# A change to a kernel

A Trainium2 kernel in Tile. Each change is traced through the code before it is run; then its result is given, and at the end why.

## The inputs

From the reference program:

~~~python
D_MODEL = 1024
BATCH = 1
SEQ = 256
DEPTH = 2
GRID_W = 64
CTX_LEN = 256
HEAD_DIM = 64
N_HEADS_A = 8
N_KV_A = 2
N_HEADS_B = 8
N_KV_B = 2
G_A = N_HEADS_A // N_KV_A
G_B = N_HEADS_B // N_KV_B
QA = N_HEADS_A * HEAD_DIM
KVA = N_KV_A * HEAD_DIM
QB = N_HEADS_B * HEAD_DIM
KVB = N_KV_B * HEAD_DIM
IN_PROJ_WIDTH = QA + 2 * KVA + QB + 2 * KVB
IN_SPLITS = (QA, QA + KVA, QA + 2 * KVA, QA + 2 * KVA + QB, QA + 2 * KVA + QB + KVB)
MIX_OUT_WIDTH = QA + QB
WINDOW = 128
Q_BLOCK = 128
ROPE_THETA = 10000.0
ATTN_SCALE = HEAD_DIM ** -0.5
CONV_WIDTH = 3
D_FF = 2816
N_EXPERTS = 8
TOP_K = 2
D_FF_EXPERT = 3584
N_ADA = 6
EPS = 1e-6
N_ATTN_LAYERS = (DEPTH + 1) // 2
N_CONV_LAYERS = DEPTH // 2
kernel_name = 'hybrid_dit_gqa_window_shortconv_moe'
_drawn_inputs = setup_inputs
def setup_inputs(seed: int = 0) -> dict:
    key = jax.random.key(seed)
    ks = jax.random.split(key, 25)
    f32 = jnp.float32
    D = D_MODEL
    NE, NO = N_ATTN_LAYERS, N_CONV_LAYERS
    def nrm(k, shape, scale):
        return jax.random.normal(k, shape, f32) * scale
    return {
        'x': nrm(ks[0], (BATCH, SEQ, D), 1.0),
        'c': nrm(ks[1], (BATCH, D), 1.0),
        'ctx': nrm(ks[2], (BATCH, CTX_LEN, D), 1.0),
        'c_ctx': nrm(ks[3], (D,), 1.0),
        'ada_w': nrm(ks[4], (DEPTH, D, N_ADA * D), 0.5 * D ** -0.5),
        'ada_b': nrm(ks[5], (DEPTH, N_ADA * D), 0.01),
        'norm1_g': 1.0 + nrm(ks[6], (DEPTH, D), 0.05),
        'norm2_g': 1.0 + nrm(ks[7], (DEPTH, D), 0.05),
        'attn_w_in': nrm(ks[8], (NE, D, IN_PROJ_WIDTH), D ** -0.5),
        'attn_w_out': nrm(ks[9], (NE, MIX_OUT_WIDTH, D), MIX_OUT_WIDTH ** -0.5),
        'qnorm_a': 1.0 + nrm(ks[10], (NE, HEAD_DIM), 0.05),
        'knorm_a': 1.0 + nrm(ks[11], (NE, HEAD_DIM), 0.05),
        'qnorm_b': 1.0 + nrm(ks[12], (NE, HEAD_DIM), 0.05),
        'knorm_b': 1.0 + nrm(ks[13], (NE, HEAD_DIM), 0.05),
        'sink_b': nrm(ks[14], (NE, N_HEADS_B), 0.5),
        'ffn_w_gate': nrm(ks[15], (NE, D, D_FF), D ** -0.5),
        'ffn_w_up': nrm(ks[16], (NE, D, D_FF), D ** -0.5),
        'ffn_w_down': nrm(ks[17], (NE, D_FF, D), D_FF ** -0.5),
        'conv_w_in': nrm(ks[18], (NO, D, 3 * D), D ** -0.5),
        'conv_w': nrm(ks[19], (NO, CONV_WIDTH, D), CONV_WIDTH ** -0.5),
        'conv_w_out': nrm(ks[20], (NO, D, D), D ** -0.5),
        'router_w': nrm(ks[21], (NO, D, N_EXPERTS), D ** -0.5),
        'moe_w_gate': nrm(ks[22], (NO, N_EXPERTS, D, D_FF_EXPERT), D ** -0.5),
        'moe_w_up': nrm(ks[23], (NO, N_EXPERTS, D, D_FF_EXPERT), D ** -0.5),
        'moe_w_down': nrm(ks[24], (NO, N_EXPERTS, D_FF_EXPERT, D), D_FF_EXPERT ** -0.5),
    }
def setup_inputs(seed=0):
    import zlib
    import numpy as np
    out = dict(_drawn_inputs(seed))
    spreads = {}
    factors = {'qnorm_a': 8.0, 'knorm_a': 8.0, 'qnorm_b': 8.0, 'knorm_b': 8.0, 'sink_b': 8.0}
    for name, (base, spread) in spreads.items():
        noise = np.random.default_rng([zlib.crc32(name.encode()), seed]).standard_normal(out[name].shape)
        drawn = base * np.exp(spread * noise) if base else spread * noise
        out[name] = jnp.asarray(drawn.astype(out[name].dtype))
    for name, factor in factors.items():
        out[name] = (out[name] * factor).astype(out[name].dtype)
    return out
~~~

## The kernel

This version passes the check below. Parts that the changes do not touch are left out, as marked.

~~~python
from contextlib import ExitStack
import numpy as np
import concourse.bass as bass
import concourse.tile as tile
from concourse import mybir
F32 = mybir.dt.float32
F32R = mybir.dt.float32r
I32 = mybir.dt.int32
AF = mybir.ActivationFunctionType
OP = mybir.AluOpType
AX = mybir.AxisListType
D = 1024
KD = D // 128
S = 256
NT = S // 128
NE = 8
FC = 512
NFC = 3584 // FC
NG = 2816 // 256
EPS = 1e-6
NEG = -1e30
V_C, V_CC, V_N1, V_N2, V_AB, V_CW, V_R = 0, 1, (2, 4), (3, 5), (6, 12), 18, 21
C_TRI, C_M0, C_M1, C_IO, C_COS, C_SIN, C_NSIN, C_LT8, C_END = (0, 128, 256, 384, 512, 576, 640, 704, 768)
def trunk(ctx, tc, i, out, dbg=None):
# ... lines 25 to 27 left out
    def pool(name, bufs, space=None, side="left"):
        kw = {"space": space} if space else {"side": side}
        return tc.tile_pool(name=name, bufs=bufs, reuse_waits="tile", **kw)
    PS = bass.MemoryType.PSUM
    const = ctx.enter_context(pool("const", 1))
    small = ctx.enter_context(pool("small", 2))
    raw1 = ctx.enter_context(pool("raw1", 5))
    cur = {}
    def acc():
        return cur["acc"].tile([128, 512], F32, name="acc")
    def pm():
        return cur["pm"].tile([128, 512], F32, name="pm")
    def dump(name, ap):
        if name in dbg:
            sp.dma_start(dbg[name], ap)
    raws = [(raw1, 5)]
    turn = [0]
    def load(src, n=2048):
        order = [p for p, b in raws for _ in range(b)]
        p = order[turn[0] % len(order)]
        turn[0] += 1
        t = p.tile([128, 2048], F32, name="raw")
        sp.dma_start(t[:, :n], src)
        return t
    def parts(r, p):
        hi = p.tile([128, 1024], F32R, name="hi")
        lo = p.tile([128, 1024], F32R, name="lo")
        act.activation(hi, r, AF.Copy)
        dve.tensor_sub(lo, r, hi.bitcast(F32))
        return hi, lo
# ... lines 58 to 70 left out
    LEAD = 7
    FIRST = 4 + 3 * NG + 16
    extra = {}
    ready, at, used = {}, [0, None], [0]
    def feed(upto):
        while at[0] <= min(upto, 2 * len(order) - 1):
            u, h = divmod(at[0], 2)
            if h == 0:
                if u in extra:
                    at[1] = extra.pop(u)()
                    sp.dma_start(at[1], order[u])
                else:
                    at[1] = load(order[u])
            ready[at[0]] = parts(at[1][:, h * 1024:(h + 1) * 1024], cur["early"] if at[0] < 4 else cur["split"])
            at[0] += 1
    def take(lead=LEAD):
        feed(used[0] + lead)
        used[0] += 1
        return ready.pop(used[0] - 1)
    vec = const.tile([128, 29, 8], F32, name="vec")
    cid = const.tile([128, 130], F32, name="cid")
    cst = const.tile([128, C_END], F32, name="cst")
    x = const.tile([128, NT, D], F32, name="x")
    ident, sel = cid[:, 0:128], cid[:, 128:130]
    iota = cst[:, C_IO:C_IO + 128]
    epsd = const.tile([128, 1], F32, name="epsd")
    eps64 = const.tile([128, 1], F32, name="eps64")
    one = const.tile([128, 1], F32, name="one")
    spad = const.tile([128, KD, 32], F32, name="spad")
    ada = [const.tile([128, 6, KD, 2], F32, name=f"ada{l}") for l in range(2)]
    amod = {(l, n): const.tile([128, KD, 2], F32, name=f"amod{l}{n}") for l in range(2) for n in range(2)}
    def modulate(l, n, ks=slice(0, KD)):
        w = ks.stop - ks.start
        g = vec[:, (V_N1 if n == 0 else V_N2)[l], ks]
        r = 1 if l else 2
        dve.scalar_tensor_tensor(amod[l, n][:, ks, 0:r], ada[l][:, 3 * n + 1, ks, 0:r], 1.0,
                                 g[:, :, None].to_broadcast([128, w, r]), op0=OP.add, op1=OP.mult)
    pending = [(8 + 4 * (w - 2) + j, 0, w, j) for w in range(2, 6) for j in range(4)]
    pending += [(24 + 4 * w + j, 1, w, j) for w in range(6) for j in range(4)]
    def ada_sum(raw, ps):
        raw = raw.rearrange("p (k c) -> p k c", k=KD)
        for h in range(2):
            for q in range(4):
                kk = h * 4 + q
                pe.matmul(ps[q * 32:(q + 1) * 32, 0:256], spad[:, kk, :], raw[:, kk, :],
                          start=(h == 0), stop=(h == 1), tile_position=(0, q * 32))
    def ada_copy(ps):
        sb = small.tile([128, 256], F32, name="adasb")
        act.copy(sb, ps[:, 0:256])
        return sb
    def ada_turn(ps, sb):
        for m in range(2):
            pe.matmul(ps[:, 2 * m:2 * m + 2], sb[:, m * 128:(m + 1) * 128], sel, start=True, stop=True)
    def ada_add(ps, l, ws, k0):
        if len(ws) == 2:
            dst, bias = ada[l][:, ws[0]:ws[1] + 1, k0, :], vec[:, V_AB[l] + ws[0]:V_AB[l] + ws[1] + 1, k0]
        else:
            dst, bias = ada[l][:, ws[0], k0:k0 + 2, :], vec[:, V_AB[l] + ws[0], k0:k0 + 2]
        dve.tensor_add(dst, ps[:, 0:4].rearrange("p (m r) -> p m r", m=2), bias[:, :, None].to_broadcast([128, 2, 2]))
    class Unit:
        def __init__(self, n=0):
            self.idx, self.l, self.w, self.j = pending.pop(n)
            self.raw = load(i["ada_w"][self.idx])
        def sum(self, ps):
            self.ps = ps
            ada_sum(self.raw, ps)
        def copy(self):
            self.sb = ada_copy(self.ps)
        def turn(self):
            ada_turn(self.ps, self.sb)
        def finish(self):
            self.turn()
            self.add()
        def add(self):
            ada_add(self.ps, self.l, (self.w,), 2 * self.j)
            if self.j == 3 and self.w in (1, 4):
                modulate(self.l, (self.w - 1) // 3)
    quick = {}
    def ada_vector():
        idx, l, w, j = pending.pop(0)
        raw = load(i["ada_w"][idx]).rearrange("p (k c) -> p k c", k=KD)
        if j == 0:
            quick["a"] = ph.tile([128, 4, 256], F32, name="adav", bufs=1)
        a = quick["a"][:, j]
        dve.tensor_scalar(a, raw[:, 0], spad[:, 0, 0:1], None, op0=OP.mult)
        for k in range(1, KD):
            dve.scalar_tensor_tensor(a, raw[:, k], spad[:, k, 0:1], a, op0=OP.mult, op1=OP.add)
        quick["n"] = (l, w, j + 1)
    def ada_vector_turn():
        l, w, n = quick["n"]
        ps = pm()
        for m in range(2 * n):
            c = slice((m % 2) * 128, (m % 2) * 128 + 128)
            pe.matmul(ps[:, m:m + 1], quick["a"][:, m // 2, c], one, start=True, stop=True)
        dve.tensor_add(ada[l][:, w, 0:2 * n, 0], ps[:, 0:2 * n], vec[:, V_AB[l] + w, 0:2 * n])
        if w in (1, 4):
            modulate(l, (w - 1) // 3)
    def gate_rows(l, w, hs=(0, 1), g=None):
        g = g or cur["gate"].tile([128, D], F32, name="g")
        for h in hs:
            ps = pm()
            for k in range(4):
                pe.transpose(ps[:, k * 128:(k + 1) * 128],
                             ada[l][:, w, 4 * h + k, 0:1].to_broadcast([128, 128]), ident)
            act.copy(g[:, h * 512:(h + 1) * 512], ps)
        return g
    def root(st, ss):
        if ss.shape[1] == 2:
            dve.tensor_add(ss[:, 0:1], ss[:, 0:1], ss[:, 1:2])
        act.activation(st, ss[:, 0:1], AF.Sqrt, bias=epsd, scale=1.0 / D)
        dve.reciprocal(st, st)
    def halves(w):
        return [[p[:, 512 * h:512 * h + 512] for h in range(2)] for p in w]
    def mac(ps, hh, hl, wh, wl, first, last):
        for j, p in enumerate(ps):
            pe.matmul(p, hh, wh[j], start=first, stop=False)
        for j, p in enumerate(ps):
            pe.matmul(p, hh, wl[j], start=False, stop=False)
        for j, p in enumerate(ps):
            pe.matmul(p, hl, wh[j], start=False, stop=last)
# ... lines 191 to 195 left out
    xT = pX.enter_context(pool("xt", 1)).tile([128, KD, 512], F32, name="xT")
    vv = att.tile([128, 4, 256], F32, name="vv")
    rows = att.tile([128, 264], F32, name="rows")
    T1 = att.tile([128, NT, 4, 2, 32], F32, name="T1")
    T2 = att.tile([128, NT, 4, 2, 32], F32, name="T2")
    rq = att.tile([128, NT, 16], F32, name="rq")
    nsk = att.tile([128, 8], F32, name="nsk")
# ... lines 203 to 206 left out
    pa2 = pA2.enter_context(pool("pa2", 2))
    cur["acc"] = pP.enter_context(pool("accA", 6, PS))
    cur["pm"] = pP.enter_context(pool("pmA", 2, PS))
    hh = pa.tile([128, KD, S], F32R, name="hh")
    hl = pa.tile([128, KD, S], F32R, name="hl")
    qh_ = pa.tile([128, KD, 1024], F32R, name="qh_")
    ql_ = pa.tile([128, KD, 1024], F32R, name="ql_")
    class Row:
        pass
    def fetch(s, t):
        if s:
            r = pa2.tile([128, D], F32, name="xh")
            sp.dma_start(r, i["ctx"][t * 128:(t + 1) * 128, :])
            return r
        sp.dma_start(x[:, t], i["x"][t * 128:(t + 1) * 128, :])
        return x[:, t]
    def normed(src, s):
        dst = src if s else pa2.tile([128, D], F32, name="xh")
        ss = small.tile([128, 2], F32, name="ss")
        for h in range(2):
            c = slice(512 * h, 512 * h + 512)
            act.activation(xT[:, 2 * h:2 * h + 2, 256:512], src[:, c].rearrange("p (a b) -> p a b", a=2), AF.Square,
                           accum_out=ss[:, h:h + 1])
        st = small.tile([128, 1], F32, name="st")
        root(st, ss)
        dve.tensor_scalar(dst, src, st, None, op0=OP.mult)
        return dst
    def turned_rows(xh, s, t, g, ps):
        for k in range(4):
            kk = 4 * g + k
            pe.transpose(ps[:, k * 128:(k + 1) * 128], xh[:, kk * 128:(kk + 1) * 128], ident)
        dst = xT[:, 4 * g:4 * g + 4, s * 256 + t * 128:s * 256 + t * 128 + 128]
        (act.copy if t else dve.tensor_copy)(dst, ps.rearrange("p (k c) -> p k c", k=4))
    def modulated(k, s):
        c = slice(s * 256, (s + 1) * 256)
        full = pa2.tile([128, 256], F32, name="full")
        if s:
            dh, dl = (pa2.tile([128, 256], F32R, name=n, bufs=4) for n in ("ch", "cl"))
        else:
            dh, dl = hh[:, k], hl[:, k]
        a, b = amod[0, 0][:, k, s:s + 1], ada[0][:, 0, k, s:s + 1]
        act.activation(dh, xT[:, k, c], AF.Identity, scale=a, bias=b)
        dve.tensor_scalar(full, xT[:, k, c], a, b, op0=OP.mult, op1=OP.add)
        dve.tensor_sub(dl, full, dh.bitcast(F32))
        return dh, dl
    def w_in_parts(k, raw):
        kvh, kvl = (pa2.tile([128, 512], F32R, name=n, bufs=4) for n in ("kvh", "kvl"))
        act.activation(kvh, raw[:, 1024:1536], AF.Copy)
        act.activation(qh_[:, k], raw[:, 0:1024], AF.Copy)
        dve.tensor_sub(kvl, raw[:, 1024:1536], kvh.bitcast(F32))
        dve.tensor_sub(ql_[:, k], raw[:, 0:1024], qh_[:, k].bitcast(F32))
        return kvh, kvl
# ... lines 259 to 270 left out
    warm = small.tile([128, 1], F32, name="warm", bufs=1)
    act.activation(warm, epsd, AF.Sqrt)
    kvacc = [acc() for _ in range(2)]
    q0 = [acc() for _ in range(2)]
    kvacc += [acc() for _ in range(2)]
    hc, kv = {}, {}
    class Shift:
        def __init__(self, k, ps):
            self.k, self.ps = k, ps
            ada_sum(ada_raw[k], self.ps)
            self.sb = ada_copy(self.ps)
        def finish(self):
            ada_turn(self.ps, self.sb)
            ada_add(self.ps, 0, (0, 1), self.k)
            modulate(0, 0, slice(self.k, self.k + 1))
            modulated(self.k, 0)
    def keys(k, t):
        if t < 2:
            c = slice(t * 128, (t + 1) * 128)
            a, b = hh[:, k, c], hl[:, k, c]
        else:
            c = slice((t - 2) * 128, (t - 1) * 128)
            a, b = (p[:, c] for p in hc[k])
        mac([kvacc[t]], a, b, [kv[k][0]], [kv[k][1]], k == 0, k == KD - 1)
    def queries(ps, k, t, g=slice(0, 2)):
        c = slice(t * 128, (t + 1) * 128)
        w = [h[g] for h in halves((qh_[:, k], ql_[:, k]))]
        mac(ps, hh[:, k, c], hl[:, k, c], *w, k == 0, k == KD - 1)
    xh = [normed(src[0, t], 0) for t in range(NT)]
    step = Shift(0, kvacc[2])
    for g in range(2):
        for t in range(NT):
            turned_rows(xh[t], 0, t, g, pm())
        if g == 0:
            step.finish()
    kv[0] = w_in_parts(0, in_raw[0])
    step = Shift(1, kvacc[3])
    LAG = 2
    for k in range(KD):
# ... lines 310 to 319 left out
        if k == 0:
            src.update({(1, t): fetch(1, t) for t in range(NT)})
            step.finish()
        keys(k, 0)
        if k == KD - 1:
# ... lines 325 to 336 left out
        if k + 2 < KD:
            step.finish()
        if k >= LAG:
            keys(k - LAG, 3)
# ... lines 341 to 356 left out
    def rope(dst, src, t, g, n, tmp):
        t1 = T1[:, t, g].rearrange("p g e c -> p g (e c)")
        dve.tensor_mul(dst, src, t1[:, :, None, :].to_broadcast([128, *n, 64]))
        for e in range(2):
            dve.tensor_mul(tmp[:, :, :, e * 32:(e + 1) * 32], src[:, :, :, (1 - e) * 32:(2 - e) * 32],
                           T2[:, t, g, e][:, :, None, :].to_broadcast([128, *n, 32]))
        dve.tensor_add(dst, dst, tmp)
    pB = ExitStack()
    pb = pB.enter_context(pool("pb", 1))
    sqs = [hk.tile([128, 1024], F32, name="sq")] * 2
    qf = {(0, 1): xT[:, 4], (1, 0): xT[:, 6], (1, 1): xT[:, 7]}
    kTh = pb.tile([128, 4, 512], F32R, name="kTh")
    kTl = pb.tile([128, 4, 512], F32R, name="kTl")
    qT = {0: pb.tile([128, 16, 128], F32R, name="qT0")}
    class Keys:
        def __init__(self, s):
            self.s = s
            self.psum = kvacc[2 * s:2 * s + 2]
            self.sq = hk.tile([128, 2, 4, 64], F32, name="kj", bufs=2)
            for m in range(2):
                act.activation(self.sq[:, m].rearrange("p h c -> p (h c)"), self.psum[m][:, 0:256], AF.Square)
        def sums(self):
            self.ss = hk.tile([128, 8], F32, name="kss", bufs=2)
            dve.reduce_sum(self.ss, self.sq.rearrange("p m h c -> p (m h) c"), axis=AX.X)
            act.activation(self.ss, self.ss, AF.Sqrt, bias=epsd, scale=1.0 / 64)
        def values(self):
            for m in range(2):
                act.copy(vv[:, 2 - 2 * self.s + m], self.psum[m][:, 256:512])
        def heads(self):
            dve.reciprocal(self.ss, self.ss)
            kn = hk.tile([128, 2, 4, 64], F32, name="kn")
            tmp = hk.tile([128, 4, 64], F32, name="kt")
# ... lines 389 to 403 left out
        def turn(self, m, banks):
            kc = 2 - 2 * self.s + m
            for e, dst in enumerate((kTh, kTl)):
                for h in range(4):
                    pe.transpose(banks[e][:, h * 128:(h + 1) * 128],
                                 self.ks[:, e, 4 * m + h].rearrange("p d c -> p (d c)"), ident)
                (dve.tensor_copy if e else act.copy)(dst[:, :, kc * 128:(kc + 1) * 128],
                                                     banks[e].rearrange("p (k c) -> p k c", k=4))
    def query_squares(srcs, t, g0=0):
        for g, src in enumerate(srcs, g0):
            act.activation(sqs[t][:, 512 * g:512 * g + 512], src, AF.Square)
    def query_sums(t, g):
        dve.reduce_sum(rq[:, t, 8 * g:8 * g + 8], sqs[t][:, 512 * g:512 * g + 512].rearrange("p (h c) -> p h c", c=64),
                       axis=AX.X)
    def query_root(t):
        act.activation(rq[:, t], rq[:, t], AF.Sqrt, bias=eps64, scale=1.0)
        dve.reciprocal(rq[:, t], rq[:, t])
    class Heads:
        def __init__(self, src, t, g):
            self.t, self.g = t, g
            self.src = src.rearrange("p (h c) -> p h c", c=64)
            self.qr = pb.tile([128, 8, 64], F32, name="qr")
            self.tmp = pb.tile([128, 8, 64], F32, name="qj")
            self.qs = pb.tile([128, 8, 2, 64], F32R, name="qs")
        def half(self, e):
            dve.tensor_mul(self.tmp[:, :, e * 32:(e + 1) * 32], self.src[:, :, (1 - e) * 32:(2 - e) * 32],
                           T2[:, self.t, self.g, e][:, None, :].to_broadcast([128, 8, 32]))
        def begin(self):
            t1 = T1[:, self.t, self.g].rearrange("p e c -> p (e c)")
            dve.tensor_mul(self.qr, self.src, t1[:, None, :].to_broadcast([128, 8, 64]))
            self.half(0)
        def add(self):
            self.half(1)
            dve.tensor_add(self.qr, self.qr, self.tmp)
        def high(self):
            act.copy(self.qs[:, :, 0], self.qr)
        def low(self):
            dve.tensor_sub(self.qs[:, :, 1], self.qr, self.qs[:, :, 0].bitcast(F32))
        def turn(self, a, ps):
            for j in range(4):
                pe.transpose(ps[:, j * 128:(j + 1) * 128],
                             self.qs[:, 4 * a + j].rearrange("p e c -> p (e c)").bitcast(F32), ident)
        def store(self, a, ps, copy):
            copy(qT[self.t][:, 8 * self.g + 4 * a:8 * self.g + 4 * a + 4], ps.rearrange("p (k c) -> p k c", k=4))
# ... lines 448 to 493 left out
    oTh, oTl = (ot.tile([128, KD, S], F32R, name=n) for n in ("oTh", "oTl"))
    cur["early"] = pD.enter_context(pool("early", 4, side="right"))
    pb2 = pC.enter_context(pool("pb2", 4, side="right"))
    qT[1] = pB.enter_context(pool("pb3", 1)).tile([128, 16, 128], F32R, name="qT1")
    cur["acc"] = ctx.enter_context(pool("acc", 4, PS))
    ptp = pP.enter_context(pool("pt", 2, PS))
    oop = pP.enter_context(pool("oo", 1, PS))
    cur["pm"] = pP.enter_context(pool("ad", 1, PS))
    mask = pb2.tile([128, NT, 128], F32R, name="mask", bufs=1)
    idr = pb2.tile([128, 128], F32R, name="idr", bufs=1)
    class Pair:
        oacc = {}
        def __init__(self, t, j):
            self.t, self.j, self.kv = t, j, j // 2
        def scores(self):
            self.banks = [acc() for _ in range(2)]
            t = self.t
            for e, ps in enumerate(self.banks):
                q = qT[t][:, 2 * self.j + e]
                pe.matmul(ps, q, kTh[:, self.kv, :], start=True, stop=False)
                if self.j >= 4:
                    mk = slice(384, 512) if t == 0 else slice(256, 384)
                    pe.matmul(ps[:, mk], idr, mask[:, t], start=False, stop=False)
                pe.matmul(ps, q, kTl[:, self.kv, :], start=False, stop=True)
        def most(self):
            t, j = self.t, self.j
            self.mx = pb2.tile([128, 2], F32, name="mx")
            for e, ps in enumerate(self.banks):
                dve.reduce_max(self.mx[:, e:e + 1], ps, axis=AX.X)
            dve.scalar_tensor_tensor(self.mx, self.mx, -1.0, rq[:, t, 2 * j:2 * j + 2], op0=OP.mult, op1=OP.mult)
            if j >= 4:
                sk = nsk[:, 2 * j - 8:2 * j - 6]
                dve.tensor_tensor(self.mx, self.mx, sk, op=OP.min)
                self.ex = pb2.tile([128, 2], F32, name="ex")
                dve.tensor_sub(self.ex, self.mx, sk)
        def weights(self):
            t, j = self.t, self.j
            self.den = pb2.tile([128, 2], F32, name="den")
            self.p = []
            if j >= 4:
                act.activation(self.ex, self.ex, AF.Exp)
            for e in range(2):
                p = pb2.tile([128, 512], F32, name="p", bufs=6)
                act.activation(p, self.banks[e], AF.Exp, bias=self.mx[:, e:e + 1],
                               scale=rq[:, t, 2 * j + e:2 * j + e + 1], accum_out=self.den[:, e:e + 1])
                self.p.append(p)
        def normalise(self):
            if self.j >= 4:
                dve.tensor_add(self.den, self.den, self.ex)
            dve.reciprocal(self.den, self.den)
            for e in range(2):
                dve.tensor_scalar(self.p[e], self.p[e], self.den[:, e:e + 1], None, op0=OP.mult)
        def turn(self):
            self.tp = [ptp.tile([128, 512], F32, name="pt") for _ in range(2)]
            for e in range(2):
                for kc in range(4):
                    pe.transpose(self.tp[e][:, kc * 128:(kc + 1) * 128], self.p[e][:, kc * 128:(kc + 1) * 128], ident)
        def turned(self):
            self.pts = [pb2.tile([128, 512], F32, name="pt") for _ in range(2)]
            for e in range(2):
                act.copy(self.pts[e], self.tp[e])
        def values(self):
            t, j = self.t, self.j
            if j % 4 == 0:
                Pair.oacc[t, j // 4] = oop.tile([128, 512], F32, name="oo")
            ob = Pair.oacc[t, j // 4]
            c = slice((j % 4) * 128, (j % 4) * 128 + 128)
            for kc in range(4):
                for e in range(2):
                    pe.matmul(ob[64 * e:64 * e + 64, c], vv[:, kc, self.kv * 64:self.kv * 64 + 64],
                              self.pts[e][:, kc * 128:(kc + 1) * 128], start=(kc == 0), stop=(kc == 3),
                              tile_position=(0, 64 * e))
        def finish(self):
            if self.j % 4 == 3:
                t, j = self.t, self.j
                ks, c = slice(j - 3, j + 1), slice(t * 128, (t + 1) * 128)
                v = Pair.oacc[t, j // 4].rearrange("p (k c) -> p k c", k=4)
                act.copy(oTh[:, ks, c], v)
                dve.tensor_sub(oTl[:, ks, c], v, oTh[:, ks, c].bitcast(F32))
    def out_step(t, ws, ks):
        c = slice(t * 128, (t + 1) * 128)
        for k in ks:
            mac(mix[t], oTh[:, k, c], oTl[:, k, c], *halves(ws[k]), k == 0, k == KD - 1)
    pairs = [Pair(t, j) for t in range(NT) for j in range(8)]
    NP = len(pairs)
    later = {0: (0, 1), 4: (1, 0), 8: (1, 1)}
    stored, units = [], []
    done = []
    for n in range(NP + 3):
        unit = Unit() if n < NP else None
        units.append(unit)
        new = n // 4 * 4 if n // 4 * 4 in later else None
        for f in stored:
            f()
        stored = []
        if n >= 4:
            pairs[n - 4].finish()
        for u in done:
            u.add()
# ... lines 593 to 606 left out
        if unit:
            unit.sum(pm() if n > 1 else ptp.tile([128, 512], F32, name="pt"))
# ... lines 609 to 624 left out
        if new is not None and n >= new + 2:
            a = n - new - 2
            ps = ptp.tile([128, 512], F32, name="pt")
            more.turn(a, ps)
            stored.append(lambda a=a, ps=ps, h=more: h.store(a, ps, act.copy))
        if unit and n:
            done = units[n - 1:] if n == 1 else [unit]
            for u in done:
                u.turn()
        if NP - 4 <= n < NP:
            feed(n - NP + 4)
        if n == NP:
# ... lines 637 to 640 left out
            feed(7)
            mix = [[acc() for _ in range(2)] for _ in range(NT)]
            w_out = [take(0) for _ in range(KD)]
            out_step(0, w_out, range(4))
            g1 = gate_rows(0, 2, (0,))
        if n == NP + 1:
            feed(9)
            out_step(0, w_out, range(4, KD))
            gate_rows(0, 2, (1,), g1)
    pairs[-1].finish()
    pC.close()
    pP.close()
# ... lines 653 to 656 left out
    def add_rows(accs, g, t, h, ss):
        c = slice(512 * h, 512 * h + 512)
        tmp = mt.tile([128, 512], F32, name="rtmp")
        dve.tensor_mul(tmp, accs[t][h], g[:, c])
        dve.tensor_add(x[:, t, c], x[:, t, c], tmp)
        act.activation(tmp, x[:, t, c], AF.Square, accum_out=ss[:, h:h + 1])
    def first_rows(accs, g):
        ss = small.tile([128, 2], F32, name="ss")
        for h in range(2):
            add_rows(accs, g, 0, h, ss)
        return ss
    class Boundary:
        def __init__(self, accs, g, l, n, skip=0):
            self.accs, self.g, self.l, self.n = accs, g, l, n
            self.xs = mp.tile([128, NT, D], F32, name="xhat")
            self.units = [Unit(skip) for _ in range(4)]
        def scale(self, t, st):
            dve.tensor_scalar(self.xs[:, t, 0:512], x[:, t, 0:512], st, None, op0=OP.mult)
            act.activation(self.xs[:, t, 512:1024], x[:, t, 512:1024], AF.Copy, scale=st)
        def flip(self, t, g):
            for k in range(2):
                kk = 2 * g + k
                pe.transpose(self.turn[g][:, k, t * 128:(t + 1) * 128], self.xs[:, t, kk * 128:(kk + 1) * 128], ident)
        def hidden(self, kk, th, tl):
            ps = self.turn[kk // 2][:, kk % 2]
            a, b = amod[self.l, self.n][:, kk, 0:1], ada[self.l][:, 3 * self.n, kk, 0:1]
            full = mt.tile([128, S], F32, name="full")
            act.activation(th[:, kk], ps, AF.Identity, scale=a, bias=b)
            if kk % 2:
                act.activation(full, ps, AF.Identity, scale=a, bias=b)
            else:
                dve.tensor_scalar(full, ps, a, b, op0=OP.mult, op1=OP.add)
            dve.tensor_sub(tl[:, kk], full, th[:, kk].bitcast(F32))
        def middle(self, ss0):
            u = self.units
            ss1 = small.tile([128, 2], F32, name="ss")
            st0, st1 = (small.tile([128, 1], F32, name="st") for _ in range(2))
            root(st0, ss0)
            self.scale(0, st0)
            add_rows(self.accs, self.g, 1, 0, ss1)
            u[0].sum(acc())
            u[0].copy()
            add_rows(self.accs, self.g, 1, 1, ss1)
            u[1].sum(acc())
            u[1].copy()
            self.turn = [pm().rearrange("p (k c) -> p k c", k=2) for _ in range(4)]
            for g in range(4):
                self.flip(0, g)
            u[0].turn()
            u[2].sum(acc())
            u[1].turn()
            root(st1, ss1)
            self.scale(1, st1)
            u[0].add()
            u[1].add()
            u[2].copy()
        def next(self):
            th = ph.tile([128, KD, S], F32R, name="th", bufs=1)
            tl = ph.tile([128, KD, S], F32R, name="tl", bufs=1)
            for g in range(4):
                self.flip(1, g)
                self.hidden(2 * g, th, tl)
                self.hidden(2 * g + 1, th, tl)
                if g == 0:
                    self.units[2].turn()
                    self.units[2].add()
            ws = [take(LEAD - n) for n in range(4)]
            ps = [acc()[:, 0:S] for _ in range(4)]
            for k in range(KD):
                c = slice(k * 128, (k + 1) * 128)
                for p, (hi, lo) in zip(ps, ws):
                    pe.matmul(p, hi[:, c], th[:, k], start=(k == 0), stop=False)
                    pe.matmul(p, lo[:, c], th[:, k], start=False, stop=False)
                    pe.matmul(p, hi[:, c], tl[:, k], start=False, stop=(k == KD - 1))
            self.units[3].sum(pm())
            self.units[3].copy()
            return th, tl, ps[0:2], ps[2:4]
    def dense(ps, th, tl):
        for s in range(2):
            hi, lo = take()
            d = ps[:, s * S:(s + 1) * S]
            for k in range(KD):
                c = slice(k * 128, (k + 1) * 128)
                pe.matmul(d, hi[:, c], th[:, k], start=(k == 0), stop=False)
                pe.matmul(d, hi[:, c], tl[:, k], start=False, stop=False)
                pe.matmul(d, lo[:, c], th[:, k], start=False, stop=(k == KD - 1))
    def two(v):
        hi = ph.tile([128, 512], F32R, name="yh")
        lo = ph.tile([128, 512], F32R, name="yl")
        act.copy(hi, v)
        dve.tensor_sub(lo, v, hi.bitcast(F32))
        return hi, lo
    def project(accs, y, first):
        for s in range(2):
            w = halves(take())
            for t in range(NT):
                c = slice(s * S + t * 128, s * S + (t + 1) * 128)
                mac(accs[t], y[0][:, c], y[1][:, c], *w, first and s == 0, False)
    def project_rows(accs, ws, y, t):
        for s in range(2):
            c = slice(s * S + t * 128, s * S + (t + 1) * 128)
            mac(accs[t], y[0][:, c], y[1][:, c], *halves(ws[s]), False, s == 1)
    step = Boundary(mix, g1, 0, 1)
    ss = first_rows(mix, g1)
    feed(11)
    out_step(1, w_out, range(KD))
    step.middle(ss)
    pD.close()
    actx.close()
    ph = mctx.enter_context(pool("ph", 2))
    th, tl, *first = step.next()
    dump("x1", x)
    raw2 = ctx.enter_context(pool("raw2", 3, side="right"))
    raws.append((raw2, 3))
    ffn = [[acc() for _ in range(2)] for _ in range(NT)]
    prev = None
    def columns(v):
        return [(slice(n * S, (n + 1) * S), p) for n, p in enumerate(v)] if type(v) is list else [(slice(0, 2 * S), v)]
    for g in range(NG):
        if g:
            first = pm(), pm()
            for p in first:
                dense(p, th, tl)
        if g == 1:
            step.units[3].finish()
        if g in (4, 8):
            ada_vector_turn()
        if g == 1:
            gate = gate_rows(0, 5)
        sg = ph.tile([128, 512], F32, name="sg")
        hd = ph.tile([128, 512], F32, name="hd")
        for (c, pg), (_, pu) in zip(*map(columns, first)):
            act.activation(sg[:, c], pg, AF.Silu)
            dve.tensor_mul(hd[:, c], pu, sg[:, c])
        y = two(hd)
        if prev:
            project(ffn, prev, g == 1)
        prev = y
        ada_vector()
    act.activation(warm, epsd, AF.Sqrt)
    ws = [take(5), take(4)]
    step = Boundary(ffn, gate, 1, 0, 1)
    project_rows(ffn, ws, prev, 0)
    ss = first_rows(ffn, gate)
    project_rows(ffn, ws, prev, 1)
    step.middle(ss)
    th, tl, *first = step.next()
    dump("x2", x)
    extra[FIRST + 5] = lambda: mp.tile([128, NT, D], F32, name="xhat").rearrange("p t d -> p (t d)")
    m1 = ctx.enter_context(pool("m1", 1, side="right"))
    am, bm, rw = amod[1, 1], ada[1][:, 3], vec[:, V_R:V_R + 8, :]
    rp = m1.tile([128, KD, NE], F32, name="rp")
    br = m1.tile([128, NE], F32, name="br")
    lg = m1.tile([128, NT, NE], F32, name="lg")
    over = m1.tile([128, 1], I32, name="over")
    tri = m1.tile([128, 128], F32R, name="tri")
    ones = m1.tile([128, 128], F32R, name="ones")
    dve.tensor_copy(tri, cst[:, C_TRI:C_TRI + 128])
    dve.tensor_scalar(ones, cst[:, C_TRI:C_TRI + 128], 0.0, 1.0, op0=OP.mult, op1=OP.add)
    zp = [ph.tile([128, 2, S + 2], F32, name=f"zp{n}", bufs=1) for n in range(2)]
    for z in zp:
        dve.memset(z[:, :, 0:1], 0.0)
        dve.memset(z[:, :, S + 1:S + 2], 0.0)
    mix = [[acc() for _ in range(2)] for _ in range(NT)]
    prev = None
    for j in range(4):
        b = list(first) if j == 0 else [pm(), pm()]
        if j:
            for p in b:
                dense(p, th, tl)
        pcc, pu = b
        cs = ph.tile([128, 2, S], F32, name="sg")
        z = zp[j % 2]
        for m, ((_, p), (_, u)) in enumerate(zip(columns(pcc), columns(pu))):
            n = m + 1 if j == 0 else 2
            d = cs[:, m:n]
            act.copy(d, p.rearrange("p (k c) -> p k c", c=S))
            dve.tensor_mul(z[:, m:n, 1:S + 1], u.rearrange("p (k c) -> p k c", c=S), d)
        cv = ph.tile([128, 2, S], F32, name="hd")
        for m in range(2):
            k = 2 * j + m
            dve.tensor_scalar(cv[:, m], z[:, m, 0:S], vec[:, V_CW, k:k + 1], None, op0=OP.mult)
            for w in (1, 2):
                dve.scalar_tensor_tensor(cv[:, m], z[:, m, w:w + S], vec[:, V_CW + w, k:k + 1], cv[:, m],
                                         op0=OP.mult, op1=OP.add)
        pb_ = pm()
        dense(pb_, th, tl)
        if j in (1, 3):
            ada_vector_turn()
        if j == 1:
            gate = gate_rows(1, 2)
        dve.tensor_mul(cv, pb_.rearrange("p (k c) -> p k c", k=2), cv)
        y = two(cv.rearrange("p k c -> p (k c)"))
        if prev:
            project(mix, prev, j == 1)
        prev = y
        if j == 0:
            step.units[3].finish()
            ada_vector()
        if j in (1, 2):
            ada_vector()
        if j == 2:
            dve.tensor_mul(rp, rw, am[:, :, 0:1].to_broadcast([128, KD, NE]))
            ps = pm()
            for k in range(KD):
                pe.matmul(ps[:, 0:NE], bm[:, k, 0:1].to_broadcast([128, 128]), rw[:, k], start=(k == 0),
                          stop=(k == KD - 1))
            dve.tensor_copy(br, ps[:, 0:NE])
            units = [Unit() for _ in range(2)]
    ws = [take(6), take(5)]
    rs = const.tile([128, NT], F32, name="rs")
    flat = [pm().rearrange("p (k c) -> p k c", k=2) for _ in range(4)]
    hT = ph.tile([128, KD, S], F32, name="th", bufs=1)
    sl = m1.tile([128, NT, NE], F32R, name="sl")
    pos = m1.tile([128, NT, NE], F32, name="pos")
    lt8 = cst[:, C_LT8:C_LT8 + 64].rearrange("p (a b) -> p a b", a=8)
    def flip_rows(t, g, copy):
        c = slice(t * 128, (t + 1) * 128)
        for k in range(2):
            kk = 2 * g + k
            pe.transpose(flat[g][:, k, c], x[:, t, kk * 128:(kk + 1) * 128], ident)
        copy(hT[:, 2 * g:2 * g + 2, c], flat[g][:, :, c])
    def logits(t, ks):
        for k in ks:
            pe.matmul(pl[:, t * 8:t * 8 + 8], hT[:, k, t * 128:(t + 1) * 128], rp[:, k], start=(k == 0),
                      stop=(k == KD - 1))
    def choose(t):
        dve.scalar_tensor_tensor(lg[:, t], pl[:, t * 8:t * 8 + 8], rs[:, t:t + 1], br, op0=OP.mult, op1=OP.add)
        gt = m1.tile([128, 8, 8], F32, name="gt")
        eq = m1.tile([128, 8, 8], F32, name="eq")
        rank = m1.tile([128, NE], F32, name="rank")
        lj = lg[:, t, None, :].to_broadcast([128, 8, 8])
        li = lg[:, t, :, None].to_broadcast([128, 8, 8])
        dve.tensor_tensor(eq, lj, li, op=OP.is_equal)
        dve.tensor_tensor(gt, lj, li, op=OP.is_gt)
        dve.tensor_mul(eq, eq, lt8)
        dve.tensor_add(gt, gt, eq)
        dve.reduce_sum(rank, gt, axis=AX.X)
        dve.tensor_scalar(sl[:, t], rank, 1.5, None, op0=OP.is_lt)
    project_rows(mix, ws, prev, 0)
    ss = first_rows(mix, gate)
    project_rows(mix, ws, prev, 1)
    pl = acc()
    root(rs[:, 0:1], ss)
    for g in range(4):
        flip_rows(0, g, act.copy)
    ss = small.tile([128, 2], F32, name="ss")
    add_rows(mix, gate, 1, 0, ss)
    logits(0, range(KD))
    add_rows(mix, gate, 1, 1, ss)
    for g in range(2):
        flip_rows(1, g, act.copy)
    units[0].sum(acc())
    choose(0)
    for g in range(2, 4):
        flip_rows(1, g, dve.tensor_copy if g % 2 else act.copy)
    logits(1, range(KD))
    root(rs[:, 1:2], ss)
    units[1].sum(acc())
    choose(1)
    for u in units:
        u.copy()
    slf = sl.rearrange("p t e -> p (t e)")
    pp = acc()
    pe.matmul(pp[:, 0:16], tri, slf, start=True, stop=False)
    pe.matmul(pp[:, 8:16], ones, sl[:, 0], start=False, stop=True)
    dve.scalar_tensor_tensor(pos.rearrange("p t e -> p (t e)"), pp[:, 0:16], 1.0, slf.bitcast(F32), op0=OP.add,
                             op1=OP.mult)
    mctx.close()
    me = ctx.enter_context(pool("me", 2))
    late = ExitStack()
    lp = late.enter_context(pool("late", 1))
    for n in range(2):
        extra[FIRST + 10 + n] = lambda n=n: lp.tile([128, 2048], F32, name=f"late{n}")
    gts = m1.tile([128, NT, NE], F32, name="gts")
    def gates():
        mx = m1.tile([128, NT], F32, name="mx")
        sm = m1.tile([128, NT], F32, name="sm")
        n = pm()
        pe.matmul(n[:, 0:8], ones, sl[:, 0], start=True, stop=False)
        pe.matmul(n[:, 0:8], ones, sl[:, 1], start=False, stop=True)
        dve.reduce_max(mx, lg, axis=AX.X)
        dve.tensor_sub(gts, lg, mx[:, :, None].to_broadcast([128, NT, NE]))
        act.activation(gts, gts, AF.Exp)
        dve.tensor_mul(gts, gts, sl.bitcast(F32))
        dve.reduce_sum(sm, gts, axis=AX.X)
        dve.reciprocal(sm, sm)
        dve.tensor_mul(gts, gts, sm[:, :, None].to_broadcast([128, NT, NE]))
        most = m1.tile([128, 1], F32, name="most")
        dve.reduce_max(most, n[:, 0:8], axis=AX.X)
        dve.tensor_scalar(over, most, 128.5, None, op0=OP.is_gt)
        for u in units:
            u.finish()
        dump("lg", lg)
        dump("gts", gts)
        dump("pos", pos)
    class Expert:
        pass
    def choice(E, e, scaled):
        name, n = ("os", 1) if scaled else ("oh", 2)
        c = me.tile([128, NT, 128], F32, name=name, bufs=n)
        for t in range(NT):
            if scaled:
                dve.tensor_scalar(c[:, t], iota, pos[:, t, e:e + 1], rs[:, t:t + 1], op0=OP.is_equal, op1=OP.mult)
            else:
                dve.tensor_scalar(c[:, t], iota, pos[:, t, e:e + 1], None, op0=OP.is_equal)
        setattr(E, name, c)
    def gather(E, e, ks):
        if ks[0] == 0:
            E.eh = me.tile([128, KD, 128], F32R, name="eh")
            E.el = me.tile([128, KD, 128], F32R, name="el")
        E.ps = pm()
        for k, kk in enumerate(ks):
            for t in range(NT):
                pe.matmul(E.ps[:, k * 128:(k + 1) * 128], x[:, t, kk * 128:(kk + 1) * 128], E.os[:, t],
                          start=(t == 0), stop=(t == NT - 1))
    def gathered(E, e, ks, quick=False):
        h = me.tile([128, 512], F32, name="y", bufs=1)[:, 0:128 * len(ks)].rearrange("p (k c) -> p k c", c=128)
        for k, kk in enumerate(ks):
            ps, a, b = E.ps[:, k * 128:(k + 1) * 128], am[:, kk, 0:1], bm[:, kk, 0:1]
            act.activation(E.eh[:, kk] if quick else h[:, k], ps, AF.Identity, scale=a, bias=b)
            if quick:
                dve.tensor_scalar(h[:, k], ps, a, b, op0=OP.mult, op1=OP.add)
        ks = slice(ks[0], ks[-1] + 1)
        if not quick:
            act.copy(E.eh[:, ks], h)
        dve.tensor_sub(E.el[:, ks], h, E.eh[:, ks].bitcast(F32))
        if ks.stop == KD:
            choice(E, e, False)
    def slots(E, e):
        E.ps = pm()
        for t in range(NT):
            pe.transpose(E.ps[:, t * 128:(t + 1) * 128], E.oh[:, t], ident)
        for t in range(NT):
            pe.matmul(E.ps[:, S:S + 1], E.oh[:, t], gts[:, t, e:e + 1], start=(t == 0), stop=(t == NT - 1))
    def slotted(E):
        E.ohT = me.tile([128, S], F32R, name="ohT", bufs=3)
        E.gs = me.tile([128, 1], F32, name="gs")
        act.copy(E.ohT, E.ps[:, 0:S])
        act.copy(E.gs, E.ps[:, S:S + 1])
    def flip(C):
        C.ps = pm()
        for k in range(4):
            pe.transpose(C.ps[:, k * 128:(k + 1) * 128], C.hd[:, k * 128:(k + 1) * 128], ident)
    def turned(C):
        C.dh = me.tile([128, 512], F32R, name="dh", bufs=1)
        C.dl = me.tile([128, 512], F32R, name="dl", bufs=1)
        act.copy(C.dh, C.ps)
        dve.tensor_sub(C.dl, C.ps, C.dh.bitcast(F32))
    def hidden_part(C):
        sg = me.tile([128, 512], F32, name="sg", bufs=1)
        act.activation(sg, C.g, AF.Silu)
        C.hd = me.tile([128, 512], F32, name="hd", bufs=1)
        dve.tensor_mul(C.hd, C.u, sg)
    def output(E, q):
        if "y" not in cur:
            late.close()
            cur["y"] = ctx.enter_context(pool("ys", 4))
        y = me.tile([128, 512], F32, name="y", bufs=1)
        yh = cur["y"].tile([128, 512], F32R, name="yh")
        yl = cur["y"].tile([128, 512], F32R, name="yl")
        dve.scalar_tensor_tensor(y, E.accs[q], E.gs, g2[:, 512 * q:512 * q + 512], op0=OP.mult, op1=OP.mult)
        act.copy(yh, y)
        dve.tensor_sub(yl, y, yh.bitcast(F32))
        E.ys[q] = (yh, yl)
    def scatter(pair, q, t):
        ps = pair[-1].ps = pm()
        for n, E in enumerate(pair):
            for m, y in enumerate(E.ys[q]):
                pe.matmul(ps, E.ohT[:, t * 128:(t + 1) * 128], y, start=(n + m == 0),
                          stop=(n + 1 == len(pair) and m == 1))
    def scattered(pair, q, t):
        c = slice(512 * q, 512 * q + 512)
        if "macc" not in cur:
            cur["macc"] = mp.tile([128, NT, D], F32, name="xhat")
        macc = cur["macc"]
        dve.tensor_add(macc[:, t, c], (x if pair[0] is experts[0] else macc)[:, t, c], pair[-1].ps)
    hooks = {}
    def hook(n, p, f, *a):
        hooks.setdefault((n, p), []).append((f, a))
    def run(n, p):
        for f, a in hooks.pop((n, p), []):
            f(*a)
    experts = [Expert() for _ in range(NE)]
    for e, E in enumerate(experts):
        E.ys = [None, None]
        n = e * NFC
        if e:
            hook(n - 4, 10, choice, E, e, True)
            for g in range(2):
                ks = range(4 * g, 4 * g + 4)
                hook(n - 3 + g, 2, gather, E, e, ks)
                hook(n - 3 + g, 4, gathered, E, e, ks)
            hook(n - 1, 2, slots, E, e)
            hook(n - 1, 3, slotted, E)
        if e + 1 < NE:
            for q in range(2):
                hook(n + NFC + 1 + q, 0, output, E, q)
            if e % 2:
                pair = experts[e - 1:e + 1]
                for m in range(4):
                    hook(n + NFC + 2 + m, 6, scatter, pair, m // 2, m % 2)
                    hook(n + NFC + 2 + m, 8, scattered, pair, m // 2, m % 2)
    choice(experts[0], 0, True)
    for g in range(4):
        ks = range(2 * g, 2 * g + 2)
        gather(experts[0], 0, ks)
        gathered(experts[0], 0, ks, True)
    g2 = cur["gate"].tile([128, D], F32, name="g")
    hook(1, 1, gates)
    hook(3, 2, gate_rows, 1, 5, (0, 1), g2)
    hook(2, 2, slots, experts[0], 0)
    hook(2, 3, slotted, experts[0])
    last, final = None, len(chunks) - 1
    for n in range(len(chunks)):
        e, c = chunks[n]
        E = experts[e]
        if c == 0:
            E.accs = [acc(), acc()]
        C = Expert()
        C.g, C.u = pm(), pm()
        for p in range(8):
            run(n, p)
            if last and p == 3:
                flip(last)
            if last and p == 4:
                turned(last)
            half, m, j = p // 4, (p // 2) % 2, p % 2
            hi, lo = take(LEAD if n < final else 3)
            for k in range(2):
                f = slice(k * 512, (k + 1) * 512)
                kk = 4 * half + 2 * j + k
                mac([C.u if m else C.g], E.eh[:, kk], E.el[:, kk], [hi[:, f]], [lo[:, f]],
                    kk == 0, kk == KD - 1)
        for p in range(8, 12):
            run(n, p)
            if p == (8 if n == 0 else 9):
                hidden_part(C)
            if last:
                s = p - 8
                w = take(LEAD if n < final else 2)
                k = slice(s * 128, (s + 1) * 128)
                r = last.c * 4 + s
                mac(last.E.accs, last.dh[:, k], last.dl[:, k], *halves(w), r == 0, r == 4 * NFC - 1)
        C.E, C.c = E, c
        last = C
    flip(last)
    turned(last)
    ends = {(q, t): pm() for q in range(2) for t in range(NT)}
    def end(E, q, t, first):
        for m, y in enumerate(E.ys[q]):
            pe.matmul(ends[q, t], E.ohT[:, t * 128:(t + 1) * 128], y, start=first and m == 0, stop=not first and m == 1)
    macc = cur["macc"]
    for q, t in ends:
        end(experts[-2], q, t, True)
    w = [halves(take(3)) for _ in range(4)]
    for q in range(2):
        for s in range(4):
            k = slice(s * 128, (s + 1) * 128)
            mac(E.accs[q:q + 1], last.dh[:, k], last.dl[:, k], w[s][0][q:q + 1], w[s][1][q:q + 1], False, s == 3)
    output(E, 0)
    for t in range(NT):
        end(E, 0, t, False)
    y = me.tile([128, 512], F32, name="sg", bufs=1)
    dve.scalar_tensor_tensor(y, E.accs[1], E.gs, g2[:, 512:1024], op0=OP.mult, op1=OP.mult)
    for t in range(NT):
        pe.matmul(ends[1, t], E.ohT[:, t * 128:(t + 1) * 128].bitcast(F32), y, start=False, stop=True)
    for q, t in ends:
        c = slice(512 * q, 512 * q + 512)
        dve.tensor_add(macc[:, t, c], macc[:, t, c], ends[q, t])
        sp.dma_start(out[t * 128:(t + 1) * 128, c], macc[:, t, c])
    manual.close()
    flag = nc.values_load(over[0:1, 0:1], min_val=0, max_val=1)
    with tc.If(flag > 0):
        spill(tc, i, out, load, pm, acc, me, m1, x, macc, rs, am, bm, pos, gts, g2, iota, ident)
def spill(tc, i, out, load, pm, acc, me, m1, x, macc, rs, am, bm, pos, gts, g2, iota, ident):
    nc = tc.nc
    pe, act, dve, sp = nc.tensor, nc.scalar, nc.vector, nc.sync
    p2 = m1.tile([128, NT, NE], F32, name="p2")
    dve.tensor_scalar(p2, pos, 128.0, None, op0=OP.subtract)
    for e in range(NE):
        oh = me.tile([128, NT, 128], F32, name="oh")
        os = me.tile([128, NT, 128], F32, name="os", bufs=1)
        for t in range(NT):
            dve.tensor_scalar(oh[:, t], iota, p2[:, t, e:e + 1], None, op0=OP.is_equal)
            dve.tensor_scalar(os[:, t], oh[:, t], rs[:, t:t + 1], None, op0=OP.mult)
        h = me.tile([128, KD, 128], F32, name="eh")
        for g in range(2):
            ps = pm()
            for k in range(4):
                kk = 4 * g + k
                for t in range(NT):
                    pe.matmul(ps[:, k * 128:(k + 1) * 128], x[:, t, kk * 128:(kk + 1) * 128], os[:, t],
                              start=(t == 0), stop=(t == NT - 1))
            for k in range(4):
                kk = 4 * g + k
                dve.tensor_scalar(h[:, kk], ps[:, k * 128:(k + 1) * 128], am[:, kk, 0:1], bm[:, kk, 0:1],
                                  op0=OP.mult, op1=OP.add)
        accs = [acc(), acc()]
        for c in range(NFC):
            pg, pu = pm(), pm()
# ... lines 1158 to 1163 left out
            sg = me.tile([128, 512], F32, name="sg", bufs=1)
            act.activation(sg, pg, AF.Silu)
            hd = me.tile([128, 512], F32, name="hd", bufs=1)
# ... lines 1167 to 1170 left out
            dT = me.tile([128, 512], F32, name="y", bufs=1)
# ... lines 1172 to 1180 left out
        ohT = me.tile([128, 512], F32, name="sg", bufs=1)
# ... lines 1182 to 1185 left out
        for q in range(2):
            c = slice(512 * q, 512 * q + 512)
            y = me.tile([128, 512], F32, name="y", bufs=1)
# ... lines 1189 to 1218 left out
def layout(x, c, ctx, c_ctx, ada_w, ada_b, norm1_g, norm2_g, attn_w_in, attn_w_out, qnorm_a, knorm_a, qnorm_b,
           knorm_b, sink_b, ffn_w_gate, ffn_w_up, ffn_w_down, conv_w_in, conv_w, conv_w_out, router_w, moe_w_gate,
           moe_w_up, moe_w_down):
    A = np.ascontiguousarray
    def col(v):
        return np.asarray(v).reshape(-1, KD, 128).transpose(2, 0, 1)
# ... lines 1225 to 1235 left out
    aw = np.asarray(ada_w).reshape(2, KD, 128, 6, D)
    units = [np.concatenate([aw[0, :, :, w, k * 128:(k + 1) * 128] for w in range(2)], axis=2) for k in range(KD)]
    for l in range(2):
        for w in range(2 if l == 0 else 0, 6):
            units += [aw[l, :, :, w, j * 256:(j + 1) * 256] for j in range(4)]
    a["ada_w"] = A(np.stack(units).transpose(0, 2, 1, 3)).reshape(48, 128, 2048)
    heads = lambda o, n: (o + 64 * np.arange(n)[:, None] + de[None, :]).reshape(-1)
    order = np.concatenate([heads(0, 8), heads(768, 8), heads(512, 2), heads(1280, 2),
# ... lines 1244 to 1257 left out
def kernel(**inputs):
    import concourse.bacc as bacc
    from concourse.bass_utils import run_bass_kernel_spmd
    arrays = {f"in_{n}_dram": a for n, a in layout(**inputs).items()}
    nc = bacc.Bacc("TRN2", target_bir_lowering=False, num_devices=1)
    ins = {n[3:-5]: nc.dram_tensor(n, a.shape, mybir.dt.from_np(a.dtype), kind="ExternalInput").ap()
           for n, a in arrays.items()}
    out = nc.dram_tensor("out_0_dram", (S, D), F32, kind="ExternalOutput").ap()
    with tile.TileContext(nc) as tc, ExitStack() as ctx:
        trunk(ctx, tc, ins, out)
    r = run_bass_kernel_spmd(nc, [arrays], core_ids=[0])
    return r.results[0]["out_0_dram"].reshape(1, S, D)
~~~

## The check

Each version is built for the chip and then run in the instruction-level simulator with its race detector on. The run must end, and the outputs must be finite and agree with the reference within bounds. A version can fail by a data race, a semaphore race, a deadlock, NaN or inf, wrong values, a read of memory that it has not written, or a refusal by the build. The simulator fills memory that was never written with NaN and refuses most reads of bytes that still belong to an earlier tile. Tile gives a tile its slot at its first write; tiles of one tag take their slots in the order in which the code first writes them, while other ready work may be reordered; a deadlock over slots is found when the kernel is built.

## Change 1, to the kernel above

~~~diff
--- before.py
+++ after.py
@@ -865,7 +865,6 @@
             units = [Unit() for _ in range(2)]
     ws = [take(6), take(5)]
     rs = const.tile([128, NT], F32, name="rs")
-    flat = [pm().rearrange("p (k c) -> p k c", k=2) for _ in range(4)]
     hT = ph.tile([128, KD, S], F32, name="th", bufs=1)
     sl = m1.tile([128, NT, NE], F32R, name="sl")
     pos = m1.tile([128, NT, NE], F32, name="pos")
@@ -893,11 +892,14 @@
         dve.tensor_add(gt, gt, eq)
         dve.reduce_sum(rank, gt, axis=AX.X)
         dve.tensor_scalar(sl[:, t], rank, 1.5, None, op0=OP.is_lt)
+    units[0].sum(pm())
     project_rows(mix, ws, prev, 0)
     ss = first_rows(mix, gate)
+    units[0].copy()
     project_rows(mix, ws, prev, 1)
     pl = acc()
     root(rs[:, 0:1], ss)
+    flat = [pm().rearrange("p (k c) -> p k c", k=2) for _ in range(4)]
     for g in range(4):
         flip_rows(0, g, act.copy)
     ss = small.tile([128, 2], F32, name="ss")
@@ -906,7 +908,6 @@
     add_rows(mix, gate, 1, 1, ss)
     for g in range(2):
         flip_rows(1, g, act.copy)
-    units[0].sum(acc())
     choose(0)
     for g in range(2, 4):
         flip_rows(1, g, dve.tensor_copy if g % 2 else act.copy)
@@ -914,8 +915,7 @@
     root(rs[:, 1:2], ss)
     units[1].sum(acc())
     choose(1)
-    for u in units:
-        u.copy()
+    units[1].copy()
     slf = sl.rearrange("p t e -> p (t e)")
     pp = acc()
     pe.matmul(pp[:, 0:16], tri, slf, start=True, stop=False)
~~~

### Trace

1. Hunks, in diff order.
 - Hunk 1 removes the early `flat = [pm()...]`, four PSUM tiles of the `pm` tag.
 - Hunk 2 adds `units[0].sum(pm())` before `project_rows(mix, ws, prev, 0)`, adds `units[0].copy()` after `first_rows`, and puts the `flat` line after `root(rs[:, 0:1], ss)`.
 - Hunk 3 removes `units[0].sum(acc())`.
 - Hunk 4 replaces the copy loop with `units[1].copy()`.

2. Names and shapes. `units` is made at j == 2. By then `pending` has been consumed down to l=1, w=5, j=2 and j=3, so `units[0]` is (1,5,2). `sum` writes `ps[q*32:(q+1)*32, 0:256]`, 1 KiB per partition inside one 2 KiB bank, in four quadrants. ScalarE then reads it into `adasb`. TensorE to PSUM and PSUM to ScalarE are both legal. `flat` is first used by `flip_rows(0, 0, ...)`, after its new line, so no name is read too early.

3. Accumulation bits. Each quadrant gets h=0 with start and h=1 with stop, both in the same columns. The bank is not shared with `mix`, which lives in the `acc` tag, so the open `mix` groups lose no bits. This closes.

4. `acc` slots. The pool has 4: `mix` takes all of them, and `pl` waits for `mix[0][0]`, which `first_rows` releases. Then come `units[1]` and `pp`, one tile fewer than before. `E.accs` of expert 0 follows. There is no added pressure here.

5. `adasb` comes from `small` with two buffers. `units[0]` and `units[1]` hold one each until `gates()`, as many as before. The earlier users, `step.units`, finished at j == 0. This closes.

6. Number of `pm` slots. The head of that pool is left out. PSUM has 8 banks and `acc` keeps 4 for the rest of the kernel, so at most 4 remain. `self.turn` and `ends` each hold four `pm` tiles at once, so the count is 4.

7. How long does the new `pm` tile of `units[0]` live? `copy` is not its last access. `Unit.sum` sets `self.ps = ps`; `finish` calls `ada_turn(self.ps, self.sb)`, which writes columns 0:4 of the same tile, and `ada_add(self.ps, ...)` reads them. The only call is `for u in units: u.finish()` in `gates()`, placed by `hook(1, 1, gates)` in chunk 1. The slot is held from before `project_rows` until then.

8. Run `flat` by hand. Slot A holds `units[0].ps`. The j=3 tiles `pcc`, `pu` and `pb_` are drained by the convolution. `flip_rows(0, 0)` takes B, `flip_rows(0, 1)` takes C and `flip_rows(0, 2)` takes D. `flip_rows(0, 3)` first writes `flat[3]` and finds no slot free.

9. Who frees one? A is freed by `finish` in `gates()`, after the gathers and all of chunk 0. B, C and D are freed only after `flip_rows(1, 0..2)`, since `flat[g]` is used for both row blocks. In written order all of these stand behind `flip_rows(0, 3)` on TensorE. `logits(0, range(KD))` needs `hT` for k = 6 and 7, which come from `flat[3]`, and it also stands before `flip_rows(1, 0)`. In order, then, the queue stops at the eighth-bank request: five live `pm` tiles for four slots.

10. Can reordering break the cycle? By data alone, `ada_turn` of `units[0]` needs only `sb` and `sel`, and `flip_rows(1, 0)` needs only `x[:, 1]`. A scheduler free to move them ahead of the blocked transpose could release A or B. The trunk's opening lines are left out, and `manual`, closed just before `values_load`, is not defined in the printed part. Whether TensorE work may be pulled forward inside it is not shown. The Trainium skill does not say.

11. Correction to step 9: the cycle is certain only where the written order holds. The rest of the code keeps to that order: the one-slot `pm` of the attention loop is emptied by `u.add()` before each new `unit.sum`, and the earlier version kept both units in `acc` while `flat` filled `pm`.

12. The remaining moves. `units[1].copy()` still follows `units[1].sum`. `pp` needs a third `acc` slot, available after `add_rows`. `gates()` itself requests `n = pm()`, behind the same blockage.

13. Weighing. No race, unwritten read or wrong value was found. The one fault is slot demand in `pm`: `units[0].ps` outlives all of `flat`, whose four tiles must live together. The forecast is a deadlock over slots found by the build; the remaining doubt is whether later ready work may overtake.

Verdict before the run: it deadlocks (chance of passing: 23 in 100).

### Result

The version deadlocked.

~~~text
DeadlockException: Deadlock detected!
Tile raw_5630 (needed by I-5631, InstDMACopy from kernel.py::50) is waiting for a slot of tag 'raw' (without tag= or offset=, a tile's tag is its name) of pool 'raw1' (bufs=5); all of that tag's slots are held by raw_5052, raw_5499, raw_5515, raw_5559, raw_5581.
Tile pm_5341 (needed by I-5351, InstMatmult from kernel.py::876) is waiting for a slot of tag 'pm' (without tag= or offset=, a tile's tag is its name) of pool 'pm' (bufs=4); all of that tag's slots are held by pm_5290, pm_5338, pm_5339, pm_5340.
If the tiles on a line above must be live at the same time, raise bufs= for their tag or give some of them another tag.
  line 1266, in kernel: with tile.TileContext(nc) as tc, ExitStack() as ctx:
~~~

## Trying a fix

Steps 7 to 9 found it: likely `pm_5290` is `units[0].ps`, `pm_5338` to `pm_5340` are three `flat` tiles, and `pm_5341` is the fourth, for four slots. `units[0]` must finish before `flat`. The `raw1` line likely follows, as `units[1].sum` stands behind.

~~~diff
--- before.py
+++ after.py
@@ -898,4 +898,5 @@
     units[0].copy()
     project_rows(mix, ws, prev, 1)
+    units[0].finish()
     pl = acc()
     root(rs[:, 0:1], ss)
@@ -946,6 +947,5 @@
         dve.reduce_max(most, n[:, 0:8], axis=AX.X)
         dve.tensor_scalar(over, most, 128.5, None, op0=OP.is_gt)
-        for u in units:
-            u.finish()
+        units[1].finish()
         dump("lg", lg)
         dump("gts", gts)
~~~

The turn and add of `units[0]` now precede the first write of `flat`, so its `pm` slot is free for the fourth tile. The early sum and copy stay. `ada[1]` row 5 is read only by the later `gate_rows`, and `units[1]` keeps its `acc` tile. The remaining risk is another slot wait behind the `raw1` line, whose holders are not all identified; it looks like a consequence. Chance of passing: 92 in 100.

The patched version passed the check.

The run confirms that `pm` then has a slot for all of `flat`, and that the `raw1` wait goes too, so it was a consequence; the patched version was not run on a chip. The patch cures the fault for the check and keeps the early `sum` and `copy`. It gives up the deferral of the turn and add of `units[0]` to `gates()` in chunk 1. The two hunks were not tested singly.

## Why change 1 failed

The rule that decides is that a slot is held until the last access of its tile, and the tiles of a tag that are live together must fit its `bufs`. It comes from the message and the code. In the passing kernel before the change, `units[0].sum(acc())` kept this tile out of `pm`, so `flat` alone filled the four slots.

On a chip. The build stops while the instructions are being ordered, so no program exists and nothing reaches a chip.

The trace in hindsight. Steps 7 to 9 decided it. One phrase is false, in step 9: "the eighth-bank request". Four `acc` and four `pm` slots already make eight banks, so `flat[3]` is the fifth `pm` request and would need a ninth. The (1,5,2) of `units[0]` holds on recount: 40 pending units less 16, 4, 11, 4 and 3 leave two. Step 6 inferred the pool size past a left-out head, and the message confirms bufs=4. Step 10's doubt is settled: no reordering released a slot. The trace did not foresee the `raw` wait, which was no second fault: it went with the first in the patched version.

To carry over. When a tile is moved to another pool's tag, follow it to its last access, not to its first copy out, and add it to the tiles of that tag that must be live together until then.
